# Pass 1 of the RWKV mix: key normalisation folded into the b vector on VectorE, with the two LoRA products issued bank by bank

A Trainium2 kernel in raw Bass, reviewed for correctness before it was run.

## The reference

~~~python
import math
import jax, jax.numpy as jnp
from jax import lax
import numpy as np
D_MODEL = 1024
BATCH = 1
SEQ = 2048
DEPTH = 1
CHUNK = 64
D_MIX = D_MODEL
HEAD_DIM = 64
NORM_EPS = 1e-6
RWKV_WIDTH = D_MIX // 2
RWKV_HEADS = RWKV_WIDTH // HEAD_DIM
DECAY_LORA = 32
ICLR_LORA = 32
GATE_LORA = 96
RWKV_COLS = 3 * RWKV_WIDTH + DECAY_LORA + ICLR_LORA + GATE_LORA
GN_EPS = 64e-5
ATT_WIDTH = D_MIX - RWKV_WIDTH
ATT_Q_HEADS = ATT_WIDTH // HEAD_DIM
ATT_KV_HEADS = 2
ATT_GROUP = ATT_Q_HEADS // ATT_KV_HEADS
WINDOW = 128
WINDOW_CHUNKS = WINDOW // CHUNK
KEY_BAND = WINDOW_CHUNKS * CHUNK
ATT_COLS = (ATT_Q_HEADS + 2 * ATT_KV_HEADS) * HEAD_DIM
IN_COLS = RWKV_COLS + ATT_COLS
REL_BUCKETS = 32
REL_MAX_DIST = 128
NEG_INF = -1e30
N_GROUPS = 4
EXPERTS_PER_GROUP = 8
N_EXPERTS = N_GROUPS * EXPERTS_PER_GROUP
TOP_K = 2
D_EXPERT = D_MODEL // 2
ROW_BLOCK = 128
kernel_name = "hybrid_rwkv7_swa_sink_hmoe_block"
def rms_norm(x, g):
    xf = x.astype(jnp.float32)
    y = xf * lax.rsqrt(jnp.mean(jnp.square(xf), axis=-1, keepdims=True) + NORM_EPS)
    return (y * g.astype(jnp.float32)).astype(x.dtype)
def modulate(h, shift, scale):
    return h * (1 + scale[:, None, :]) + shift[:, None, :]
def t5_bucket(rel):
    half = REL_BUCKETS // 2
    exact = half // 2
    bucket = jnp.where(rel > 0, half, 0)
    n = jnp.abs(rel)
    nf = jnp.maximum(n, 1).astype(jnp.float32)
    large = exact + (jnp.log(nf / exact) / math.log(REL_MAX_DIST / exact) * (half - exact)).astype(jnp.int32)
    large = jnp.minimum(large, half - 1)
    return bucket + jnp.where(n < exact, n, large)
def wkv7_scan(r, w, k, v, a, b):
    Bb, S, H, N = r.shape
    def step(state, inp):
        r_t, w_t, k_t, v_t, a_t, b_t = inp
        sa = jnp.einsum('bhvk,bhk->bhv', state, a_t)
        state = (state * w_t[:, :, None, :] + sa[..., None] * b_t[:, :, None, :]
                 + v_t[..., None] * k_t[:, :, None, :])
        y = jnp.einsum('bhvk,bhk->bhv', state, r_t)
        return state, y
    xs = (jnp.moveaxis(r, 1, 0), jnp.moveaxis(w, 1, 0), jnp.moveaxis(k, 1, 0),
          jnp.moveaxis(v, 1, 0), jnp.moveaxis(a, 1, 0), jnp.moveaxis(b, 1, 0))
    state0 = jnp.zeros((Bb, H, N, N), jnp.float32)
    _, ys = lax.scan(step, state0, xs)
    return jnp.moveaxis(ys, 0, 1)
def rwkv7_time_mix(feat, shift_mix, w0, w2, a0, a2, g2, k_k, k_a, r_k, ln_w, ln_b):
    Bb, S, _ = feat.shape
    H, N, C = RWKV_HEADS, HEAD_DIM, RWKV_WIDTH
    prev = jnp.pad(feat, ((0, 0), (1, 0), (0, 0)))[:, :S]
    feat = feat + (prev - feat) * shift_mix
    r, k, v, w_lo, a_lo, g_lo = jnp.split(
        feat, [C, 2 * C, 3 * C, 3 * C + DECAY_LORA, 3 * C + DECAY_LORA + ICLR_LORA], axis=-1)
    w = -jax.nn.softplus(-(w0 + jnp.tanh(w_lo) @ w2)) - 0.5
    decay = jnp.exp(-jnp.exp(w.astype(jnp.float32)))
    iclr = jax.nn.sigmoid(a0 + a_lo @ a2)
    gate = jax.nn.sigmoid(g_lo) @ g2
    def heads(t):
        return t.reshape(Bb, S, H, N).astype(jnp.float32)
    kk = heads(k * k_k)
    kk = kk / jnp.maximum(jnp.linalg.norm(kk, axis=-1, keepdims=True), 1e-12)
    k = k * (1 + (iclr - 1) * k_a)
    r_h, k_h, v_h, a_h = heads(r), heads(k), heads(v), heads(iclr)
    y = wkv7_scan(r_h, heads(decay), k_h, v_h, -kk, kk * a_h)
    mu = jnp.mean(y, axis=-1, keepdims=True)
    var = jnp.mean(jnp.square(y - mu), axis=-1, keepdims=True)
    y = (y - mu) * lax.rsqrt(var + GN_EPS) * ln_w.reshape(H, N).astype(jnp.float32) \
        + ln_b.reshape(H, N).astype(jnp.float32)
    y = y + jnp.sum(r_h * k_h * r_k.astype(jnp.float32), axis=-1, keepdims=True) * v_h
    return (y.reshape(Bb, S, C) * gate).astype(feat.dtype)
def swa_sink_attention(q, k, v, q_g, k_g, sinks, rel_bias):
    Bb, S = q.shape[0], q.shape[1]
    nC = S // CHUNK
    q = rms_norm(q, q_g).astype(jnp.float32)
    k = rms_norm(k, k_g).astype(jnp.float32)
    v = v.astype(jnp.float32)
    qc = q.reshape(Bb, nC, CHUNK, ATT_KV_HEADS, ATT_GROUP, HEAD_DIM)
    def band(t):
        tc = t.reshape(Bb, nC, CHUNK, ATT_KV_HEADS, HEAD_DIM)
        tp = jnp.pad(tc, ((0, 0), (WINDOW_CHUNKS - 1, 0), (0, 0), (0, 0), (0, 0)))
        return jnp.concatenate([tp[:, j:j + nC] for j in range(WINDOW_CHUNKS)], axis=2)
    kb, vb = band(k), band(v)
    logits = jnp.einsum('bcqhgd,bckhd->bhgcqk', qc, kb) * (HEAD_DIM ** -0.5)
    i = jnp.arange(CHUNK)[:, None]
    j = jnp.arange(KEY_BAND)[None, :]
    rel = j - (WINDOW_CHUNKS - 1) * CHUNK - i
    bias = rel_bias.astype(jnp.float32)[t5_bucket(rel)]
    bias = jnp.transpose(bias, (2, 0, 1)).reshape(ATT_KV_HEADS, ATT_GROUP, 1, CHUNK, KEY_BAND)
    c_idx = jnp.arange(nC)[:, None]
    valid = (c_idx - (WINDOW_CHUNKS - 1) + (jnp.arange(KEY_BAND) // CHUNK)[None, :]) >= 0
    logits = jnp.where(valid[:, None, :], logits + bias, NEG_INF)
    sink = jnp.broadcast_to(
        sinks.astype(jnp.float32).reshape(1, ATT_KV_HEADS, ATT_GROUP, 1, 1, 1),
        logits.shape[:-1] + (1,))
    probs = jax.nn.softmax(jnp.concatenate([logits, sink], axis=-1), axis=-1)[..., :KEY_BAND]
    out = jnp.einsum('bhgcqk,bckhd->bcqhgd', probs, vb)
    return out.reshape(Bb, S, ATT_WIDTH)
def hier_moe(h, grp_w, grp_b, exp_w, exp_b, w1, w3, w2):
    Bb, S, D = h.shape
    T = Bb * S
    ht = h.reshape(T, D)
    grp_logits = (ht @ grp_w + grp_b).astype(jnp.float32)
    grp = jnp.argmax(grp_logits, axis=-1)
    grp_gate = jnp.take_along_axis(jax.nn.softmax(grp_logits, axis=-1), grp[:, None], axis=-1)[:, 0]
    exp_logits = (ht @ exp_w + exp_b).astype(jnp.float32).reshape(T, N_GROUPS, EXPERTS_PER_GROUP)
    exp_logits = jnp.take_along_axis(exp_logits, grp[:, None, None], axis=1)[:, 0]
    top_val, top_idx = lax.top_k(exp_logits, TOP_K)
    top_w = jax.nn.softmax(top_val, axis=-1) * grp_gate[:, None]
    expert = grp[:, None] * EXPERTS_PER_GROUP + top_idx
    A = T * TOP_K
    e_flat = expert.reshape(A)
    tok_flat = jnp.repeat(jnp.arange(T, dtype=jnp.int32), TOP_K)
    w_flat = top_w.reshape(A)
    order = jnp.argsort(e_flat)
    e_sorted = e_flat[order]
    counts = jnp.bincount(e_flat, length=N_EXPERTS)
    padded = (counts + ROW_BLOCK - 1) // ROW_BLOCK * ROW_BLOCK
    pad_end = jnp.cumsum(padded)
    pad_start = pad_end - padded
    start = jnp.cumsum(counts) - counts
    dest = pad_start[e_sorted] + jnp.arange(A) - start[e_sorted]
    n_blocks = -(-(A + N_EXPERTS * (ROW_BLOCK - 1)) // ROW_BLOCK)
    R = n_blocks * ROW_BLOCK
    row_tok = jnp.full((R,), T, jnp.int32).at[dest].set(tok_flat[order])
    row_w = jnp.zeros((R,), jnp.float32).at[dest].set(w_flat[order])
    block_e = jnp.minimum(
        jnp.searchsorted(pad_end, jnp.arange(n_blocks) * ROW_BLOCK, side='right'), N_EXPERTS - 1)
    x_pad = jnp.concatenate([ht, jnp.zeros((1, D), ht.dtype)], axis=0)
    xb = x_pad[row_tok].reshape(n_blocks, ROW_BLOCK, D)
    def expert_block(args):
        xblk, e = args
        return (jax.nn.silu(xblk @ w1[e]) * (xblk @ w3[e])) @ w2[e]
    yb = lax.map(expert_block, (xb, block_e)).reshape(R, D)
    out = jnp.zeros((T + 1, D), h.dtype).at[row_tok].add((yb * row_w[:, None]).astype(h.dtype))
    return out[:T].reshape(Bb, S, D)
def setup_inputs(seed: int = 0) -> dict:
    key = jax.random.key(seed)
    ks = jax.random.split(key, 32)
    L, D, C = DEPTH, D_MODEL, RWKV_WIDTH
    nrm = jax.random.normal
    f32 = jnp.float32
    return {
        "x": nrm(ks[0], (BATCH, SEQ, D), f32),
        "c": nrm(ks[1], (BATCH, D), f32),
        "ada_w": nrm(ks[2], (L, D, 6 * D), f32) * D ** -0.5,
        "ada_b": nrm(ks[3], (L, 6 * D), f32) * 0.02,
        "norm1_g": 1.0 + 0.05 * nrm(ks[4], (L, D), f32),
        "w_in": nrm(ks[5], (L, D, IN_COLS), f32) * D ** -0.5,
        "rwkv_shift_mix": jax.random.uniform(ks[6], (L, RWKV_COLS), f32),
        "rwkv_w0": jax.random.uniform(ks[7], (L, C), f32, minval=-6.0, maxval=1.0),
        "rwkv_w2": nrm(ks[8], (L, DECAY_LORA, C), f32) * 0.1,
        "rwkv_a0": nrm(ks[9], (L, C), f32) * 0.1,
        "rwkv_a2": nrm(ks[10], (L, ICLR_LORA, C), f32) * 0.5 * ICLR_LORA ** -0.5,
        "rwkv_g2": nrm(ks[11], (L, GATE_LORA, C), f32) * GATE_LORA ** -0.5,
        "rwkv_k_k": 0.85 + 0.05 * nrm(ks[12], (L, C), f32),
        "rwkv_k_a": 1.0 + 0.05 * nrm(ks[13], (L, C), f32),
        "rwkv_r_k": 0.1 * nrm(ks[14], (L, RWKV_HEADS, HEAD_DIM), f32),
        "rwkv_ln_w": 1.0 + 0.05 * nrm(ks[15], (L, C), f32),
        "rwkv_ln_b": 0.01 * nrm(ks[16], (L, C), f32),
        "q_norm_g": 1.0 + 0.05 * nrm(ks[17], (L, HEAD_DIM), f32),
        "k_norm_g": 1.0 + 0.05 * nrm(ks[18], (L, HEAD_DIM), f32),
        "attn_sinks": 0.5 * nrm(ks[19], (L, ATT_Q_HEADS), f32),
        "rel_bias": 0.5 * nrm(ks[20], (REL_BUCKETS, ATT_Q_HEADS), f32),
        "w_out": nrm(ks[21], (L, D_MIX, D), f32) * D_MIX ** -0.5,
        "norm2_g": 1.0 + 0.05 * nrm(ks[22], (L, D), f32),
        "router_grp_w": nrm(ks[23], (L, D, N_GROUPS), f32) * D ** -0.5,
        "router_grp_b": 0.01 * nrm(ks[24], (L, N_GROUPS), f32),
        "router_exp_w": nrm(ks[25], (L, D, N_EXPERTS), f32) * D ** -0.5,
        "router_exp_b": 0.01 * nrm(ks[26], (L, N_EXPERTS), f32),
        "exp_w1": nrm(ks[27], (L, N_EXPERTS, D, D_EXPERT), f32) * D ** -0.5,
        "exp_w3": nrm(ks[28], (L, N_EXPERTS, D, D_EXPERT), f32) * D ** -0.5,
        "exp_w2": nrm(ks[29], (L, N_EXPERTS, D_EXPERT, D), f32) * D_EXPERT ** -0.5,
    }
def reference(x, c, ada_w, ada_b, norm1_g, w_in, rwkv_shift_mix, rwkv_w0, rwkv_w2, rwkv_a0,
              rwkv_a2, rwkv_g2, rwkv_k_k, rwkv_k_a, rwkv_r_k, rwkv_ln_w, rwkv_ln_b, q_norm_g,
              k_norm_g, attn_sinks, rel_bias, w_out, norm2_g, router_grp_w, router_grp_b,
              router_exp_w, router_exp_b, exp_w1, exp_w3, exp_w2):
    Bb, S, _ = x.shape
    q_end = RWKV_COLS + ATT_Q_HEADS * HEAD_DIM
    k_end = q_end + ATT_KV_HEADS * HEAD_DIM
    for l in range(DEPTH):
        mod = jax.nn.silu(c) @ ada_w[l] + ada_b[l]
        sh1, sc1, gt1, sh2, sc2, gt2 = jnp.split(mod, 6, axis=-1)
        h = modulate(rms_norm(x, norm1_g[l]), sh1, sc1)
        proj = h @ w_in[l]
        y_rwkv = rwkv7_time_mix(proj[..., :RWKV_COLS], rwkv_shift_mix[l], rwkv_w0[l],
                                rwkv_w2[l], rwkv_a0[l], rwkv_a2[l], rwkv_g2[l], rwkv_k_k[l],
                                rwkv_k_a[l], rwkv_r_k[l], rwkv_ln_w[l], rwkv_ln_b[l])
        q = proj[..., RWKV_COLS:q_end].reshape(Bb, S, ATT_Q_HEADS, HEAD_DIM)
        k = proj[..., q_end:k_end].reshape(Bb, S, ATT_KV_HEADS, HEAD_DIM)
        v = proj[..., k_end:].reshape(Bb, S, ATT_KV_HEADS, HEAD_DIM)
        y_att = swa_sink_attention(q, k, v, q_norm_g[l], k_norm_g[l], attn_sinks[l],
                                   rel_bias).astype(h.dtype)
        y = jnp.concatenate([y_rwkv.astype(h.dtype), y_att], axis=-1) @ w_out[l]
        x = x + gt1[:, None, :] * y
        h2 = modulate(rms_norm(x, norm2_g[l]), sh2, sc2)
        x = x + gt2[:, None, :] * hier_moe(h2, router_grp_w[l], router_grp_b[l], router_exp_w[l],
                                           router_exp_b[l], exp_w1[l], exp_w3[l], exp_w2[l])
    return x
_drawn_inputs = setup_inputs
def setup_inputs(seed=0):
    import zlib
    import numpy as np
    out = dict(_drawn_inputs(seed))
    spreads = {}
    factors = {'rwkv_a0': 2.852,
     'rwkv_ln_b': 17.936,
     'q_norm_g': 6.086,
     'k_norm_g': 5.202,
     'attn_sinks': 64.0,
     'router_grp_b': 15.307,
     'router_exp_b': 3.917,
     'rwkv_ln_w': 2.837}
    for name, (base, spread) in spreads.items():
        noise = np.random.default_rng([zlib.crc32(name.encode()), seed]).standard_normal(out[name].shape)
        drawn = base * np.exp(spread * noise) if base else spread * noise
        out[name] = __import__('jax').numpy.asarray(drawn.astype(out[name].dtype))
    for name, factor in factors.items():
        out[name] = (out[name] * factor).astype(out[name].dtype)
    return out
~~~

## The kernel before

This version passed the check below.

Parts that the change does not touch are left out, as marked.

~~~python
from contextlib import ExitStack
import numpy as np
import concourse.bass as bass
from concourse import mybir
F32 = mybir.dt.float32
I32 = mybir.dt.int32
U32 = mybir.dt.uint32
ALU = mybir.AluOpType
ACT = mybir.ActivationFunctionType
AX = mybir.AxisListType
D = 1024
T = 2048
P = 128
NT = T // P
KD = D // P
CHUNK = 64
HD = 64
C = 512
H = C // HD
CC = C // P
LORA_WA = 64
LORA_G = 96
RW_COLS = 3 * C + LORA_WA + LORA_G
QH, KVH = 8, 2
IN_COLS = RW_COLS + (QH + 2 * KVH) * HD
NF = 3 * CC + 2
LAMBDA = float(np.exp(-0.5))
NEG = -1e30
KEYS = 192
RELS = 192
REL_PITCH = 256
NG, EG, NE, FE = 4, 8, 32, 512
NR = NG + NE
LANES = 4
LR = P // LANES
NB = -(-((2 * T + NE * (LR - 1)) // LR) // LANES)
FULL_BLOCKS = NB - NT
assert FULL_BLOCKS > 0
COLS_PER_TURN = 8
PIECES = 3
PIECE = 4096
NLOAD = PIECES * (NE + LANES - 1)
PIECE_LOADS = (NLOAD - NLOAD // 2, NLOAD // 2)
LEVELS = (1, 2, 4, 8, 16, 32)
ADA_PIECES = (0, 1, 2, 3, 4, 5, 6, 7, 8, 9, 10, 11)
MOD1 = 4
MOD_COLS = {0: ("b1", 0), 1: ("b1", 4), 2: ("s1", 0), 3: ("s1", 4), 6: ("b2", 0), 7: ("b2", 4), 8: ("s2", 0), 9: ("s2", 4)}
MOD_GATES = {4: ("gt1", 0), 5: ("gt1", 512), 10: ("gt2", 0), 11: ("gt2", 512)}
COLS = {}
# ... lines 50 to 54 left out
NCOLS = _at
ROWS = {}
# ... lines 57 to 60 left out
NROWS = _at
CONSTS = {}
# ... lines 63 to 68 left out
NCONST = _at
PK = {}
# ... lines 71 to 75 left out
NPK = _at
def shape_constants():
# ... lines 78 to 83 left out
    put("scan", np.tile((np.arange(C) % CHUNK != 0)[None, :], (P, 1)))
# ... lines 85 to 94 left out
    put("iota_e", np.tile(np.arange(NE)[None], (P, 1)))
    put("group_e", np.tile(np.arange(NE)[None] // EG, (P, 1)))
    put("cand_e", (np.arange(P)[:, None] % NE) == np.arange(NE)[None])
    put("cand", np.stack([np.arange(P) // NE, np.arange(P) % NE, np.arange(P)], 1))
    put("iota_l", np.tile(np.arange(P)[None], (P, 1)))
# ... lines 100 to 114 left out
IN_GROUPS = {"r": ("A0", 0), "k": ("A1", 1), "v": ("A0", 2), "lora": ("A1", 3)}
class Sync:
    def __init__(self, nc, ctx):
        self.nc, self.ctx, self.sems = nc, ctx, {}
    def __getitem__(self, name):
        if name not in self.sems:
            self.sems[name] = self.ctx.enter_context(self.nc.semaphore("s_" + name))
# ... lines 122 to 126 left out
class Banks:
# ... lines 128 to 138 left out
    def wait_free(self, pe, bank, use, t):
        self.sync.wait(pe, f"{self.prefix}{bank}_free", self._nth(bank, use, t))
    def full(self, ins, bank):
        ins.then_inc(self.sync[f"{self.prefix}{bank}_full"], 1)
    def wait_full(self, eng, bank, use, t):
# ... lines 144 to 152 left out
class Arena:
    def __init__(self, tensor, at=0):
        self.tensor, self.at = tensor, at
    def take(self, width):
        a = self.tensor[:, self.at:self.at + width]
        self.at += width
        return a
def split(ap, a):
    return ap.rearrange("p (a b) -> p a b", a=a)
def per_channel(col, n):
    p, k = col.shape
    return col.unsqueeze(2).to_broadcast([p, k, n])
def setup(nc, S, ps, V, ins, dram):
# ... lines 166 to 171 left out
    with nc.Block() as block:
# ... lines 173 to 193 left out
        def _(act):
            act.dma_start(V["rel_bias"][0:32, :], ins["rel_bias"]).then_inc(S["onehot"], 16)
            act.dma_start(V["onehot"][0:32, :], ins["onehot"]).then_inc(S["onehot"], 16)
            act.dma_start(V["x"], dram["x"][0:P, :]).then_inc(S["x"], 16)
            act.dma_start(V["rows"], ins["rows"].to_broadcast([P, NROWS])).then_inc(S["params"], 16)
            act.dma_start(V["w2"][0:32, :], ins["w2"]).then_inc(S["params"], 16)
            act.dma_start(V["w2"][32:64, :], ins["a2"]).then_inc(S["params"], 16)
            act.dma_start(V["g2"][0:LORA_G, :], ins["g2"]).then_inc(S["params"], 16)
            act.wait_ge(S["cols"], 16)
            act.activation(V["csig"], col("c"), ACT.Sigmoid).then_inc(S["csig"], 1)
            act.wait_ge(S["bias_mm"], 1)
            act.activation(V["bias_sb"][0:QH, :], ps[0][0:QH, 0:RELS], ACT.Copy).then_inc(S["bias_copied"], 1)
            act.wait_ge(S["bias_copied"], 1)
            act.dma_start(shifted[:, :, 0:RELS], V["bias_sb"][0:QH, :].unsqueeze(1).to_broadcast([QH, CHUNK, RELS])
                          ).then_inc(S["bias_out"], 16)
            act.wait_ge(S["x"], 16)
# ... lines 210 to 216 left out
        def _(pe):
            pe.wait_ge(S["onehot"], 32)
            pe.matmul(ps[0][0:QH, 0:RELS], V["rel_bias"][0:32, :], V["onehot"][0:32, :],
                      start=True, stop=True).then_inc(S["bias_mm"], 1)
            pe.wait_ge(S["cs"], 2)
            pe.wait_ge(S["consts"], 16)
# ... lines 223 to 231 left out
        @block.gpsimd
        def _(pool):
            pool.memset(V["bias"], NEG).then_inc(S["bias_fill"], 1)
            for name in ("raw", "qkv1", "Pm", "kT"):
                pool.memset(V[name], 0.0)
            pool.memset(V["minus_half"], -0.5)
            pool.memset(V["Pb"], 1.0)
            pool.memset(V["S"], 0.0)
            pool.drain()
            pool.wait_ge(S["msx"], 1)
            pool.tensor_tensor(V["rsx"], V["msx"], V["minus_half"][:, 0:1], ALU.pow).then_inc(S["rsx"], 1)
        @block.vector
        def _(dve):
            dve.wait_ge(S["csig"], 1)
            dve.tensor_tensor(V["cs"], V["csig"], col("c"), ALU.mult).then_inc(S["cs"], 1)
            dve.drain()
            dve.tensor_copy(V["cs32"], per_channel(V["cs"], LR)).then_inc(S["cs"], 1)
            dve.tensor_scalar(V["omka"], col("k_a"), -1.0, 1.0, ALU.mult, ALU.add)
            dve.wait_ge(S["ssx"], 1)
            dve.tensor_scalar(V["msx"], V["ssx"], 1.0 / D, 1e-6, ALU.mult, ALU.add).then_inc(S["msx"], 1)
            dve.wait_ge(S["rsx"], 1)
            dve.tensor_scalar(V["x"], V["x"], V["rsx"][:, 0:1], None, ALU.mult).then_inc(S["xn"], 1)
            for n in range(MOD1):
                dve.wait_ge(S["ada_used"], n + 1)
                dve.tensor_copy(V["mod"][n % 2], ps[2 + n % 2][:, :]).then_inc(S["mod_read"], 1)
                dve.wait_ge(S["mod_T"], n + 1)
                add_cols(dve, V, n, ps[4 + n % 2]).then_inc(S["mod_added"], 1)
            dve.wait_ge(S["consts"], 16)
            dve.tensor_tensor(V["rksel"], per_channel(col("r_k"), 2),
                              V["k"]("headsel").unsqueeze(1).to_broadcast([P, CC, 2]), ALU.mult)
            dve.drain()
            dve.scalar_tensor_tensor(V["s1"], V["s1"], 1.0, col("n1g"), ALU.add, ALU.mult)
def load_ada(eng, S, slots, ins, n):
    eng.dma_start(slots[n % 2].rearrange("p k n -> p (k n)"), ins["ada"][n]).then_inc(S[f"ada_in{n % 2}"], 16)
def mod_rows(pe, out, cs32, piece):
    for kk in range(KD // LANES):
        for j in range(LANES):
# ... lines 269 to 272 left out
def mod_cols(pe, out, rows, every32):
    for i in range(4):
        mm = pe.matmul(out[:, 4 * i:4 * i + 4], rows[:, P * i:P * i + P], every32[:, 0:4], start=True, stop=True)
    return mm
def add_cols(dve, V, n, sums):
# ... lines 278 to 283 left out
def pass1(nc, S, ps, V, W, ins, dram, nt):
    B = Banks(S, "a", USES1, nt, ahead=("xT", "r", "k", "v", "lora", "q", "kv"))
    bank = {b: ps[i] for b, i in BANK1.items()}
    k, col, row, pk = V["k"], V["col"], V["row"], V["pk"]
    ident = k("ident")
    heads4 = lambda h: (64 * (h % 2), h // 2)
    ORDER = (("xT", 1), ("x", 2), ("lora1", 0), ("kk", 0), ("att1", 0), ("in_r1", 1), ("in_r2", 1), ("ew1", 0),
             ("in_k1", 1), ("ev_r", 1), ("ew2", 0), ("in_k2", 1), ("nbc", 0), ("att2", 0), ("in_v1", 1), ("in_v2", 1),
             ("ev_k", 1),
             ("ew3", 0), ("att3_0", 0), ("in_wa", 1),
             ("tok1", 0), ("exp_0", 0), ("in_g", 1), ("ev_v", 1), ("tok2", 0), ("att3_1", 0), ("exp_1", 0),
             ("in_q1", 1), ("att4_0", 0), ("in_q2", 1), ("att5_0", 0), ("ev_lora", 1), ("norm", 2),
             ("att4_1", 0), ("lora0", 1), ("in_kv", 1), ("ev_q", 1), ("att5_1", 0), ("out", 0), ("ev_kv", 1))
    def run(eng, steps):
        def tile(t, parity, front=True, back=True):
            for name, ahead in ORDER:
                if (front if ahead else back) and name in steps:
# ... lines 301 to 305 left out
    with nc.Block() as block:
        @block.sync
        def _(sp):
# ... lines 309 to 313 left out
            def store(t, b):
# ... lines 315 to 318 left out
                if isinstance(t, int) and t == nt - 2:
# ... lines 320 to 323 left out
                    sp.dma_start(W["w_router"], ins["w_router"].rearrange("(k p) n -> p k n", p=P)).then_inc(S["w_out"], 16)
                    sp.dma_start(W["gt1"], ins["gate_b"][:, 0:D].to_broadcast([P, D])).then_inc(S["gate_b"], 16)
            sp.dma_start(dram["xn2"][T:T + 1, :].rearrange("o (a n) -> (o a) n", a=4),
                         V["S"][0:4, :]).then_inc(S["zero_row"], 16)
# ... lines 328 to 331 left out
        def _(pe):
            def xT(n, b):
                S.wait(pe, "xn", n + 1)
                for half, name in enumerate(("T0", "T1")):
                    B.wait_free(pe, name, "xT", n)
                    for i in range(4):
                        c = 4 * half + i
                        mm = pe.transpose(bank[name][:, P * i:P * i + P], V["x"][:, P * c:P * c + P], ident)
                    B.full(mm, name)
            def in_group(g, part):
                name, index = IN_GROUPS[g]
                def go(n, b):
# ... lines 344 to 351 left out
                            mm = pe.matmul(bank[name][0:m, at:at + P], V["w_in"][:, kk, w0:w0 + m], V["hT"][:, kk, :],
                                           start=(kk == 0), stop=(kk == KD - 1))
                    if part == 1:
                        B.full(mm, name)
                return go
            def in_tok(g, name, w0, w, ks=range(KD)):
                def go(n, b):
                    if ks[0] == 0:
                        B.wait_free(pe, name, g, n)
                    for kk in ks:
                        mm = pe.matmul(bank[name][:, 0:w], V["hT"][:, kk, :], V["w_in"][:, kk, w0:w0 + w],
                                       start=(kk == 0), stop=(kk == KD - 1))
                    if ks[-1] == KD - 1:
                        B.full(mm, name)
                return go
            def lora1(t, b):
                S.wait(pe, "lora_in", t + 1)
                B.wait_free(pe, "C0", "zw", t)
                B.wait_free(pe, "C1", "za", t)
                for c in range(CC):
                    zw = pe.matmul(bank["C0"][:, P * c:P * c + P], V["w2"][0:32, P * c:P * c + P], V["tw"][0:32, :],
                                   start=True, stop=True)
                    za = pe.matmul(bank["C1"][:, P * c:P * c + P], V["w2"][32:64, P * c:P * c + P],
                                   V["f"][b][32:64, 3 * CC, :], start=True, stop=True)
                B.full(zw, "C0")
                B.full(za, "C1")
                B.wait_free(pe, "C2", "gate", t)
                S.wait(pe, "ya", t)
                mm = pe.matmul(bank["C2"][:, :], V["sg"][0:LORA_G, :], V["g2"][0:LORA_G, :], start=True, stop=True)
                B.full(mm, "C2")
            def nbc(t, b):
                S.wait(pe, "sq", t + 1)
                B.wait_free(pe, "C0", "nbc", t)
                for c in range(CC):
                    mm = pe.matmul(bank["C0"][:, P * c:P * c + P], k("pairs"), V["sq"][:, P * c:P * c + P],
                                   start=True, stop=True)
                B.full(mm, "C0")
            def tok(uses):
                def go(t, b):
                    S.wait(pe, "ew3", t + 1)
                    src = {"tokA": lambda c: pk["AR_v"][:, c, 0, :], "tokB": lambda c: split(pk["BT"], 4)[:, c, :],
                           "tokK": lambda c: split(pk["KT"], 4)[:, c, :], "tokV": lambda c: V["f"][b][:, 2 * CC + c, :]}
                    for use, name in uses:
                        B.wait_free(pe, name, use, t)
                        for c in range(CC):
                            mm = pe.transpose(bank[name][:, P * c:P * c + P], src[use](c), ident)
                        B.full(mm, name)
                    if uses[0][0] == "tokA":
                        return
                    S.wait(pe, "rk", t + 1)
                    B.wait_free(pe, "C3", "bon", t)
                    for c in range(CC):
                        mm = pe.matmul(bank["C3"][:, 2 * c:2 * c + 2], V["rk"][:, P * c:P * c + P], V["rksel"][:, c, :],
                                       start=True, stop=True)
                    B.full(mm, "C3")
                return go
            def att2(t, b):
                S.wait(pe, "qn", t + 1)
                for name, use, n, base in (("T0", "qT", 4, 0), ("T1", "kT", 2, C)):
                    B.wait_free(pe, name, use, t)
                    for i in range(n):
                        mm = pe.transpose(bank[name][:, P * i:P * i + P], V["qn"][:, base + P * i:base + P * i + P], ident)
                    B.full(mm, name)
            def att3(g):
                def go(t, b):
                    B.wait_read(pe, "T0", "qT", t)
                    B.wait_read(pe, "T1", "kT", t)
                    for i in range(4):
# ... lines 420 to 424 left out
                        mm = pe.matmul(bank[name][:, KEYS * (i // 2):KEYS * (i // 2) + KEYS],
                                       V["qT"][hp:hp + 64, P * c:P * c + P], V["kT_v"][hp:hp + 64, g, :],
                                       start=True, stop=True)
                        if i >= 2:
                            B.full(mm, name)
                return go
            def att4(g):
                def go(t, b):
                    S.wait(pe, "probs", 2 * t + g + 1)
                    for half, name in enumerate(("T0", "T1")):
                        B.wait_free(pe, name, f"P{g}", t)
                        for i in range(2):
                            for part in range(2):
                                mm = pe.transpose(bank[name][:, 256 * i + P * part:256 * i + P * part + P],
                                                  V["Pm_v"][:, 2 * half + i, P * part:P * part + P], ident)
                        B.full(mm, name)
                return go
            def att5(g):
# ... lines 443 to 453 left out
            run(pe, {"xT": xT, **{f"in_{g}{part + 1}": in_group(g, part) for g in "rkv" for part in range(2)},
                     "in_wa": in_group("lora", 0), "in_g": in_group("lora", 1),
                     "in_q1": in_tok("q", "A0", RW_COLS, C, range(0, 4)), "in_q2": in_tok("q", "A0", RW_COLS, C, range(4, KD)),
                     "in_kv": in_tok("kv", "A1", RW_COLS + C, 2 * P), "lora1": lora1, "nbc": nbc,
                     "tok1": tok((("tokA", "T0"), ("tokB", "T1"))), "tok2": tok((("tokK", "T0"), ("tokV", "T1"))),
                     "att2": att2, "att3_0": att3(0), "att3_1": att3(1), "att4_0": att4(0), "att4_1": att4(1),
                     "att5_0": att5(0), "att5_1": att5(1)})
        @block.scalar
        def _(act):
# ... lines 463 to 505 left out
            def kk(t, b):
                S.wait(act, "kkr", t + 1)
                B.wait_full(act, "C3", "bon", t - 1)
                act.activation(V["sq"], V["kk"], ACT.Square).then_inc(S["sq"], 1)
            def ew1(t, b):
                S.wait(act, "ew3", t)
                for name, use, out, bias in (("C0", "zw", "sw", "w0"), ("C1", "za", "sa", "a0")):
                    B.wait_full(act, name, use, t)
                    for c in range(CC):
                        a = act.activation(V[out][:, P * c:P * c + P], bank[name][:, P * c:P * c + P], ACT.Sigmoid,
                                           bias=col(bias)[:, c:c + 1])
                    B.free(a, name)
                S.wait(act, "stored", 16 * t)
                B.wait_full(act, "C2", "gate", t)
                B.free(act.activation(pk["gate"], bank["C2"][:, :], ACT.Copy), "C2")
            def ew2(t, b):
                S.wait(act, "cum", t + 1)
                act.activation(V["Pb_v"][:, :, 1:65], split(V["cum"], 8), ACT.Exp, scale=-LAMBDA)
                act.activation(V["Pinv"], V["cum"], ACT.Exp, scale=LAMBDA).then_inc(S["decay"], 1)
            def tok(use):
# ... lines 526 to 528 left out
                return go
            def att1(t, b):
                act.drain()
                B.wait_read(act, "A1", "kv", t)
# ... lines 533 to 557 left out
            run(act, {"norm": norm, "xT": xT, "ev_r": ev("r"), "ev_k": ev("k"), "ev_v": ev("v"), "ev_lora": ev("lora"),
                      "ev_q": ev_q, "ev_kv": ev_kv, "lora0": lora1, "kk": kk, "ew1": ew1, "ew2": ew2, "tok1": tok("tokA"),
                      "tok2": tok("tokK"), "att1": att1,
                      "att2": att2, "exp_0": att3(0), "exp_1": att3(1), "att4_0": att4(0), "att4_1": att4(1)})
        @block.gpsimd
        def _(pool):
            def norm(n, b):
                if isinstance(n, int) and n >= nt:
                    return
                S.wait(pool, "msx", n + 1)
                pool.tensor_tensor(V["rsx"], V["msx"], V["minus_half"][:, 0:1], ALU.pow).then_inc(S["rsx"], 1)
            def ev(g):
                name, index = IN_GROUPS[g]
                m = LORA_G if g == "lora" else P
                c0, c1 = (12, 14) if g == "lora" else (4 * index, 4 * index + 4)
                def go(n, b):
                    B.wait_read(pool, name, g, n)
                    S.wait(pool, "feat", 4 * n + index)
                    raw = V["raw_v"]
                    pool.tensor_tensor(V["delta"][0:m, 0:c1 - c0, :], raw[0:m, c0:c1, 0:P], raw[0:m, c0:c1, 1:P + 1],
                                       ALU.subtract).then_inc(S["delta"], 1)
                    pool.drain()
                    pool.tensor_copy(raw[0:m, c0:c1, 0:1], raw[0:m, c0:c1, P:P + 1]).then_inc(S["hist"], 1)
                return go
            def att1(t, b):
                S.wait(pool, "ms10", t + 1)
                pool.tensor_tensor(V["rs10"], V["ms10"], V["minus_half"], ALU.pow).then_inc(S["rs10"], 1)
            def ew2(t, b):
                B.wait_read(pool, "C0", "nbc", t)
                pool.tensor_tensor(V["sq"], V["sq"], V["minus_half"][:, 0:1].to_broadcast([P, C]), ALU.pow).then_inc(S["ninv"], 1)
            def ew3(t, b):
                S.wait(pool, "kp", t + 1)
                B.wait_full(pool, "C3", "bon", t - 1)
                pool.tensor_tensor(V["rk"], V["f"][b][:, 0:4, :].rearrange("p c n -> p (c n)"), V["kp"],
                                   ALU.mult).then_inc(S["rk"], 1)
            run(pool, {"norm": norm, "ev_r": ev("r"), "ev_k": ev("k"), "ev_v": ev("v"), "ev_lora": ev("lora"),
                       "att1": att1, "ew2": ew2, "ew3": ew3})
        @block.vector
        def _(dve):
            def norm(n, b):
                if isinstance(n, int) and n >= nt:
                    return
                S.wait(dve, "ssx", n + 1)
                dve.tensor_scalar(V["msx"], V["ssx"], 1.0 / D, 1e-6, ALU.mult, ALU.add).then_inc(S["msx"], 1)
                S.wait(dve, "rsx", n + 1)
                dve.tensor_scalar(V["x"], V["x"], V["rsx"][:, 0:1], None, ALU.mult).then_inc(S["xn"], 1)
            def ev(g):
                name, index = IN_GROUPS[g]
                m = LORA_G if g == "lora" else P
                c0, c1 = (12, 14) if g == "lora" else (4 * index, 4 * index + 4)
                def go(n, b):
                    S.wait(dve, "delta", 4 * n + index + 1)
                    for c in range(c0, c1):
                        i = dve.scalar_tensor_tensor(V["f"][b][0:m, c, :], V["delta"][0:m, c - c0, :],
                                                     col("mix")[0:m, c:c + 1], V["raw_v"][0:m, c, 1:P + 1],
                                                     ALU.mult, ALU.add)
                    i.then_inc(S["feat"], 1)
                return go
            def att1(t, b):
                S.wait(dve, "sqk", t + 1)
                dve.tensor_reduce(V["ms10"], split(V["sqk"], 10), AX.X, ALU.add)
                dve.drain()
                dve.tensor_scalar(V["ms10"], V["ms10"], 1.0 / HD, 1e-6, ALU.mult, ALU.add).then_inc(S["ms10"], 1)
                S.wait(dve, "rs10", t + 1)
                B.wait_full(dve, "T1", "kT", t - 1)
                qk = V["qkv"][b]
                qn = split(V["qn"][:, 0:C], QH)
                kn = V["qn"][:, C:C + 256].rearrange("p (a e n) -> p a e n", a=2, e=2)
                dve.tensor_tensor(qn, split(qk[:, 0:C], QH), per_channel(V["rs10"][:, 0:8], HD), ALU.mult)
                dve.tensor_tensor(split(V["kn"], 2), split(qk[:, C:C + P], 2), per_channel(V["rs10"][:, 8:10], HD), ALU.mult)
                dve.drain()
                dve.tensor_tensor(qn, qn, row("q_g").unsqueeze(1).to_broadcast([P, QH, HD]), ALU.mult)
                kg = row("k_g").unsqueeze(1).to_broadcast([P, 2, HD])
                dve.tensor_tensor(kn[:, :, 0, :], split(V["kn"], 2), kg, ALU.mult)
                dve.tensor_tensor(kn[:, :, 1, :], split(V["kn"], 2), kg, ALU.mult).then_inc(S["qn"], 1)
            def kk(t, b):
                fk = V["f"][b][:, CC:2 * CC, :]
                dve.tensor_tensor(split(V["kk"], CC), fk, per_channel(col("k_k"), P), ALU.mult).then_inc(S["kkr"], 1)
            def ew2(t, b):
                B.wait_read(dve, "C0", "zw", t)
                dve.tensor_tensor_scan(V["cum"], k("scan"), V["sw"], 0.0, ALU.mult, ALU.add).then_inc(S["cum"], 1)
                B.wait_full(dve, "C0", "nbc", t)
                B.free(dve.tensor_scalar(V["sq"], bank["C0"][:, :], 1e-24, None, ALU.max), "C0")
            def ew3(t, b):
                f = V["f"][b]
                S.wait(dve, "ninv", t + 1)
                dve.scalar_tensor_tensor(V["kk"], V["kk"], -1.0, V["sq"], ALU.mult, ALU.mult)
                B.wait_read(dve, "C1", "za", t)
                for c in range(CC):
                    dve.tensor_scalar(V["kp"][:, P * c:P * c + P], V["sa"][:, P * c:P * c + P], col("k_a")[:, c:c + 1],
                                      V["omka"][:, c:c + 1], ALU.mult, ALU.add)
                dve.drain()
                S.wait(dve, "stored", 16 * t)
                dve.scalar_tensor_tensor(V["bb"], V["kk"], -1.0, V["sa"], ALU.mult, ALU.mult)
                dve.tensor_tensor(split(V["kp"], CC), split(V["kp"], CC), f[:, CC:2 * CC, :], ALU.mult).then_inc(S["kp"], 1)
                S.wait(dve, "decay", t + 1)
                Pb, AR = V["Pb_v"], pk["AR_v"]
                q4 = lambda ap: ap.rearrange("p c (q n) -> p c q n", q=2)
                dve.tensor_tensor(q4(AR[:, :, 0, :]), V["kk"].rearrange("p (c q n) -> p c q n", c=CC, q=2),
                                  Pb[:, :, 0:64].rearrange("p (c q) n -> p c q n", q=2), ALU.mult)
                dve.tensor_tensor(q4(AR[:, :, 1, :]), q4(f[:, 0:CC, :]),
                                  Pb[:, :, 1:65].rearrange("p (c q) n -> p c q n", q=2), ALU.mult)
                dve.drain()
                dve.tensor_tensor(pk["BT"], V["bb"], V["Pinv"], ALU.mult)
                dve.tensor_tensor(pk["KT"], V["kp"], V["Pinv"], ALU.mult)
                dve.tensor_copy(pk["PC"].unsqueeze(2), Pb[:, :, 64:65]).then_inc(S["ew3"], 1)
            def tok(use):
                def go(t, b):
                    B.wait_full(dve, "T1", use, t)
                    B.free(dve.tensor_copy(pk[use[3]], bank["T1"][:, :]), "T1")
                    if use == "tokB":
                        return
# ... lines 670 to 699 left out
            def att5(t, b):
                S.wait(dve, "probs", 2 * t + 2)
                dve.tensor_tensor(V["den"], V["sm"], V["es"], ALU.add)
                dve.drain()
                dve.reciprocal(V["den"], V["den"])
                dve.drain()
                S.wait(dve, "pv", 2 * t + 2)
                dve.tensor_tensor(split(pk["ya"], QH), split(bank["C2"][:, :], QH), per_channel(V["den"], HD), ALU.mult).then_inc(S["ya"], 1)
            run(dve, {"norm": norm, "ev_r": ev("r"), "ev_k": ev("k"), "ev_v": ev("v"), "ev_lora": ev("lora"),
                      "att1": att1, "kk": kk, "ew2": ew2, "ew3": ew3, "tok1": tok("tokB"), "tok2": tok("tokV"),
                      "att3_0": att3(0), "att3_1": att3(1), "att4_0": att4(0), "att4_1": att4(1), "att5_1": att5})
def views(nc, ctx):
    total = 53200
    arena = ctx.enter_context(nc.sbuf_tensor("arena", [P, total], F32))
    V = {}
    a = Arena(arena)
    for name, w in (("idx", 2 * NT), ("top_w", 2 * NT), ("s2", KD), ("b2", KD), ("consts", NCONST), ("cols", NCOLS),
                    ("rows", NROWS)):
        V[name] = a.take(w)
    V["keep_end"] = 4 * NT + 2 * KD + P
    V["k"] = lambda n: V["consts"][:, CONSTS[n][0]:CONSTS[n][1]]
    V["col"] = lambda n: V["cols"][:, COLS[n][0]:COLS[n][1]]
    V["row"] = lambda n: V["rows"][:, ROWS[n][0]:ROWS[n][1]]
    for name in ("s1", "b1"):
        V[name] = a.take(KD)
    V["omka"] = a.take(CC)
    V["minus_half"] = a.take(10)
    V["S"] = a.take(CC * HD)
    V["cs32"] = split(a.take(KD * LR), KD)
    V["base_end"] = a.at
    V["bias"] = a.take(QH * KEYS)
    V["bias_v"] = split(V["bias"], QH)
    V["bias_first"] = split(a.take(QH * 64), QH)
    V["rksel"] = split(a.take(2 * CC), CC)
    V["w2"], V["g2"] = a.take(C), a.take(C)
    w_in_at = a.at
    V["w_in"] = split(a.take(KD * IN_COLS), KD)
    V["w_in_at"] = (w_in_at, a.at)
    for name, w in (("raw", NF * (P + 1)), ("qkv0", 768), ("qkv1", 768), ("Pb", 8 * 65), ("kT", 2 * KEYS), ("Pm", 1024)):
        V[name] = a.take(w)
    V["raw_v"], V["kT_v"], V["Pm_v"] = split(V["raw"], NF), split(V["kT"], 2), split(V["Pm"], 4)
    V["Pb_v"] = split(V["Pb"], 8)
    V["qkv"] = [V["qkv0"], V["qkv1"]]
    for name, w in (("x", D), ("junk", D), ("ssx", 1), ("msx", 1), ("rsx", 1)):
        V[name] = a.take(w)
    tail = a.at
    for name, w in (("hT", D), ("delta", C), ("f0", NF * P),
                    ("f1", NF * P), ("tw", P), ("sg", P), ("sw", C), ("sa", C), ("kk", C), ("sq", C), ("cum", C), ("Pinv", C), ("kp", C),
                    ("ms10", 10), ("rs10", 10), ("qn", C + 256), ("kn", P), ("qT", C), ("L", 4 * KEYS), ("negm", 8),
                    ("sd", 8), ("sm", 8), ("es", 8), ("den", 8), ("PT", 1024), ("pk_all", NPK)):
        V[name] = a.take(w)
    V["hT"] = split(V["hT"], KD)
    V["sqk"], V["bb"], V["rk"] = V["junk"][:, 0:640], V["sw"], V["sq"]
    V["f"] = [split(V["f0"], NF), split(V["f1"], NF)]
    V["delta"], V["L"], V["PT"] = split(V["delta"], 4), split(V["L"], 4), split(V["PT"], 4)
# ... lines 755 to 757 left out
    s = Arena(arena, tail)
    V["ada_slots"] = [split(s.take(KD * 512), KD) for _ in range(2)]
    for name, w in (("csig", KD), ("cs", KD), ("onehot", RELS), ("bias_sb", RELS),
                    ("rel_bias", QH), ("mod0", 512), ("mod1", 512)):
        V[name] = s.take(w)
    assert s.at <= total, s.at
    V["mod"] = [V["mod0"], V["mod1"]]
    return V, arena, total
_LV = range(1, len(LEVELS))
# ... lines 767 to 773 left out
def views2(V, arena, total):
    a = Arena(arena, V["base_end"])
    for name, w in (("w_out", KD * D), ("w_router", KD * NR), ("gt1", D), ("pk0", NPK), ("pk1", NPK), ("MT", 4 * CHUNK * H),
# ... lines 777 to 782 left out
                    ("ada0", KD * 512), ("ada1", KD * 512), ("mod0", 512), ("mod1", 512), ("gt2", D)):
        V["2" + name] = a.take(w)
    assert a.at <= total, a.at
    W = {n[1:]: v for n, v in V.items() if n[0] == "2"}
# ... lines 787 to 802 left out
def pass2(nc, S, ps, V, W, ins, dram, nt):
    B = Banks(S, "b", USES2, nt, ahead=sum((USES2[b] for b in ("Z0", "Z1", "X0", "X1", "YE")), ()))
# ... lines 805 to 807 left out
    MT, XX, Z, ET = W["MT"], W["XX"], W["Z"], W["ET"]
    X, XT = (lambda rows, h: XX[rows, h // 4, 0, CHUNK * (h % 4):CHUNK * (h % 4) + CHUNK],
# ... lines 810 to 814 left out
    M_BANKS = (("Z0", "Z1"), ("X0", "X1"))
    MODS = len(ADA_PIECES) - MOD1
# ... lines 817 to 822 left out
    ORDER = (("Z2", 1), ("ss2", -1), ("X2", 1), ("mod0", 1), ("Z3", 1), ("norm2", -1), ("X3", 1), ("mod1", 1), ("h2T", -1), ("Z4", 1), ("h2", -1),
# ... lines 824 to 841 left out
    with nc.Block() as block:
        @block.sync
        def _(sp):
# ... lines 845 to 867 left out
            for n in range(2):
                load_ada(sp, S, W["ada"], ins, MOD1 + n)
            sp.dma_start(W["gt2"], ins["gate_b"][:, D:].to_broadcast([P, D])).then_inc(S["gate_b"], 16)
            run(sp, {**mods(mod), "load": load, "yT": residual, "res1": store_x1, "norm2": store_xn2})
            sp.wait_ge(S["gates_out"], 16)
# ... lines 873 to 875 left out
        def _(pe):
            def wait_pack(n, b):
                S.wait(pe, f"pack{b}", 16 * (n // 2) + 16 if isinstance(n, int) else 8 * (n - b) + 16)
            def M(g):
# ... lines 880 to 897 left out
                return go
            def blocks(name, lhs, rhs, heads, at=0, first=True, last=True):
                if first:
                    pe.sem_inc(S["pe_passed"], 1)
# ... lines 902 to 1122 left out
        def _(pool):
# ... lines 1124 to 1135 left out
            def var(t, b):
                S.wait(pool, "vary", t + 1)
                pool.tensor_tensor(W["rsy"], W["var"], V["minus_half"][:, 0:8], ALU.pow).then_inc(S["rsy"], 1)
            def gn1(t, b):
                B.wait_full(pool, "O1", "yT", t - 1)
                pool.tensor_tensor(split(W["vb"], H), split(W["pk"][b]["V"], H), per_channel(W["pk"][b]["bon"], HD),
                                   ALU.mult).then_inc(S["vb"], 1)
            def norm2(t, b):
                S.wait(pool, "ms2", t + 1)
                pool.tensor_tensor(W["rs2"], W["ms2"], V["minus_half"][:, 0:1], ALU.pow).then_inc(S["rs2"], 1)
            pool.memset(W["g8"], NEG).then_inc(S["g8_fill"], 1)
            run(pool, {"Ma": M(0), "Mb": M(1), **{f"Z{l - 2}": et(l) for l in _LV if l > 2}, "var": var, "gn1": gn1,
                       "ss2": norm2, "x2": et(2)})
        @block.vector
        def _(dve):
# ... lines 1151 to 1290 left out
            def mod(i):
# ... lines 1292 to 1306 left out
                if i == MODS:
                    dve.drain()
                    dve.scalar_tensor_tensor(V["s2"], V["s2"], 1.0, V["col"]("n2g"), ALU.add, ALU.mult).then_inc(S["mod2"], 1)
            dve.memset(W["pre"][:, 0:NE], 0.0)
            dve.wait_ge(S["g8_fill"], 1)
# ... lines 1312 to 1314 left out
SLOT = PIECES * PIECE
FLIGHT = 4
DUMP = LANES * SLOT - 2 * PIECE
def views3(V, arena, total):
    W = {}
# ... lines 1320 to 1365 left out
def experts(nc, S, ps, V, W, ins, dram):
# ... lines 1367 to 1375 left out
    FH = FE // 2
    with nc.Block() as block:
# ... lines 1378 to 1424 left out
        def _(pe):
            pe.wait_ge(S["pre"], 1)
            pe.matmul(ps[0][:, :], k("before"), W["ohs"], start=True, stop=False)
            pe.matmul(ps[0][:, :], k("ones"), W["pre"][:, 0:NT * NE], start=False, stop=True)
            pe.matmul(ps[1][:, 0:NE], k("ones"), W["pre"][:, NT * NE:], start=True, stop=True).then_inc(S["rank"], 1)
            pe.wait_ge(S["diag"], 1)
            pe.matmul(ps[2][:, 0:2 * P], k("ones"), W["diag"], start=True, stop=True)
            pe.matmul(ps[3][0:1, 0:NB], k("ones")[:, 0:1], W["up_to"], start=True, stop=True).then_inc(S["spread"], 1)
            pe.wait_ge(S["hot"], 1)
            for i in range(3):
# ... lines 1435 to 1523 left out
        def _(dve):
# ... lines 1525 to 1596 left out
            do(dve.tensor_scalar(W["val"][:, 6:9], W["val"][:, 6:9], 1.0, None, ALU.max))
            do(dve.tensor_tensor(W["val"][:, 6:9], W["val"][:, 6:9], W["wait0"].to_broadcast([P, 3]), ALU.subtract))
            do(dve.tensor_tensor(W["val"][:, 3:9], W["val"][:, 3:9], W["live"].to_broadcast([P, 6]), ALU.mult))
            dve.tensor_scalar(W["val"][:, 3:6], W["val"][:, 3:6], float(DUMP), None, ALU.add)
            dve.tensor_tensor(W["val"][:, 6:9], W["val"][:, 6:9], W["wait0"].to_broadcast([P, 3]), ALU.add)
            dve.wait_ge(S["spread"], 1)
            cmp3 = split(W["cmp"], 3)
# ... lines 1604 to 1639 left out
            for u in range(2 * NT // COLS_PER_TURN):
# ... lines 1641 to 1648 left out
                dve.drain()
                dve.tensor_tensor(hi, hi, per_channel(W["tok_t"][:, cols], NB + 1), ALU.mult).then_inc(S["entries"], 1)
            dve.wait_ge(S["placed"], 2 * NT // COLS_PER_TURN)
            do(dve.tensor_scalar(W["tokf"], ps[5][:, 0:NB + 1], float(2 * T), W["part"], ALU.add, ALU.add))
# ... lines 1653 to 1721 left out
def program(nc, ins, out, nt=NT, stages=9):
    with ExitStack() as ctx:
        S = Sync(nc, ctx)
        ps = [ctx.enter_context(nc.psum_tensor(f"ps{i}", [P, 512], F32)) for i in range(8)]
        V, arena, total = views(nc, ctx)
        scratch = lambda n, shape, dt=F32: nc.dram_tensor(n, shape, dt, kind="Internal").ap()
# ... lines 1728 to 1731 left out
        W = views2(V, arena, total)
# ... lines 1733 to 1737 left out
        W = views3(V, arena, total)
        experts(nc, S, ps, V, W, ins, dram)
        combine(nc, S, V, W, dram)
def expert_pieces(w1, w3, w2):
    up = np.stack([w.reshape(NE, 2, KD // 2, P, 2, FE // 2) for w in (w1, w3)], 5)
    up = up.transpose(0, 1, 3, 2, 4, 5, 6).reshape(NE, 2, P, PIECE)
    down = w2.reshape(NE, 1, FE // P, P, D).transpose(0, 1, 3, 2, 4).reshape(NE, 1, P, PIECE)
    return np.concatenate([up, down], 1).reshape(NE * PIECES, P, PIECE)
def host_arrays(inputs):
    a = {n: np.asarray(v) for n, v in inputs.items()}
    cols = np.zeros((P, NCOLS), np.float32)
    def col(name, v):
        v = v.reshape(-1)
        lo, hi = COLS[name]
# ... lines 1752 to 1768 left out
def kernel(**inputs):
# ... lines 1770 to 1773 left out
    ins = {n: nc.dram_tensor(n, v.shape, mybir.dt.from_np(v.dtype), kind="ExternalInput").ap() for n, v in arrays.items()}
    out = nc.dram_tensor("out", (T, D), F32, kind="ExternalOutput").ap()
# ... lines 1776 to 1779 left out
~~~

## The change

The removal term uses a = -kk/|kk| and b = iclr·kk/|kk| only in combinations where a per-token, per-head scale on a cancels against its inverse on b. The change therefore keeps a = -kk unnormalised and gives b the whole 1/|kk|². This replaces GpSimd's `pow` and its semaphore hop with one VectorE `reciprocal`, and the sign moves into a precomputed `nk_k`. In `lora1` the decay product fills C0 and signals it before the iclr product starts, so the decay path can begin earlier.

~~~diff
--- before.py
+++ after.py
@@ -246,8 +246,9 @@
             dve.tensor_tensor(V["cs"], V["csig"], col("c"), ALU.mult).then_inc(S["cs"], 1)
             dve.drain()
             dve.tensor_copy(V["cs32"], per_channel(V["cs"], LR)).then_inc(S["cs"], 1)
             dve.tensor_scalar(V["omka"], col("k_a"), -1.0, 1.0, ALU.mult, ALU.add)
+            dve.tensor_scalar(V["nk_k"], col("k_k"), -1.0, None, ALU.mult)
             dve.wait_ge(S["ssx"], 1)
             dve.tensor_scalar(V["msx"], V["ssx"], 1.0 / D, 1e-6, ALU.mult, ALU.add).then_inc(S["msx"], 1)
             dve.wait_ge(S["rsx"], 1)
             dve.tensor_scalar(V["x"], V["x"], V["rsx"][:, 0:1], None, ALU.mult).then_inc(S["xn"], 1)
@@ -366,16 +367,17 @@
                 return go
             def lora1(t, b):
                 S.wait(pe, "lora_in", t + 1)
                 B.wait_free(pe, "C0", "zw", t)
+                for c in range(CC):
+                    mm = pe.matmul(bank["C0"][:, P * c:P * c + P], V["w2"][0:32, P * c:P * c + P], V["tw"][0:32, :],
+                                   start=True, stop=True)
+                B.full(mm, "C0")
                 B.wait_free(pe, "C1", "za", t)
                 for c in range(CC):
-                    zw = pe.matmul(bank["C0"][:, P * c:P * c + P], V["w2"][0:32, P * c:P * c + P], V["tw"][0:32, :],
-                                   start=True, stop=True)
-                    za = pe.matmul(bank["C1"][:, P * c:P * c + P], V["w2"][32:64, P * c:P * c + P],
+                    mm = pe.matmul(bank["C1"][:, P * c:P * c + P], V["w2"][32:64, P * c:P * c + P],
                                    V["f"][b][32:64, 3 * CC, :], start=True, stop=True)
-                B.full(zw, "C0")
-                B.full(za, "C1")
+                B.full(mm, "C1")
                 B.wait_free(pe, "C2", "gate", t)
                 S.wait(pe, "ya", t)
                 mm = pe.matmul(bank["C2"][:, :], V["sg"][0:LORA_G, :], V["g2"][0:LORA_G, :], start=True, stop=True)
                 B.full(mm, "C2")
@@ -581,18 +583,15 @@
                 return go
             def att1(t, b):
                 S.wait(pool, "ms10", t + 1)
                 pool.tensor_tensor(V["rs10"], V["ms10"], V["minus_half"], ALU.pow).then_inc(S["rs10"], 1)
-            def ew2(t, b):
-                B.wait_read(pool, "C0", "nbc", t)
-                pool.tensor_tensor(V["sq"], V["sq"], V["minus_half"][:, 0:1].to_broadcast([P, C]), ALU.pow).then_inc(S["ninv"], 1)
             def ew3(t, b):
                 S.wait(pool, "kp", t + 1)
                 B.wait_full(pool, "C3", "bon", t - 1)
                 pool.tensor_tensor(V["rk"], V["f"][b][:, 0:4, :].rearrange("p c n -> p (c n)"), V["kp"],
                                    ALU.mult).then_inc(S["rk"], 1)
             run(pool, {"norm": norm, "ev_r": ev("r"), "ev_k": ev("k"), "ev_v": ev("v"), "ev_lora": ev("lora"),
-                       "att1": att1, "ew2": ew2, "ew3": ew3})
+                       "att1": att1, "ew3": ew3})
         @block.vector
         def _(dve):
             def norm(n, b):
                 if isinstance(n, int) and n >= nt:
@@ -631,25 +630,25 @@
                 dve.tensor_tensor(kn[:, :, 0, :], split(V["kn"], 2), kg, ALU.mult)
                 dve.tensor_tensor(kn[:, :, 1, :], split(V["kn"], 2), kg, ALU.mult).then_inc(S["qn"], 1)
             def kk(t, b):
                 fk = V["f"][b][:, CC:2 * CC, :]
-                dve.tensor_tensor(split(V["kk"], CC), fk, per_channel(col("k_k"), P), ALU.mult).then_inc(S["kkr"], 1)
+                dve.tensor_tensor(split(V["kk"], CC), fk, per_channel(V["nk_k"], P), ALU.mult).then_inc(S["kkr"], 1)
             def ew2(t, b):
                 B.wait_read(dve, "C0", "zw", t)
                 dve.tensor_tensor_scan(V["cum"], k("scan"), V["sw"], 0.0, ALU.mult, ALU.add).then_inc(S["cum"], 1)
                 B.wait_full(dve, "C0", "nbc", t)
                 B.free(dve.tensor_scalar(V["sq"], bank["C0"][:, :], 1e-24, None, ALU.max), "C0")
             def ew3(t, b):
                 f = V["f"][b]
-                S.wait(dve, "ninv", t + 1)
-                dve.scalar_tensor_tensor(V["kk"], V["kk"], -1.0, V["sq"], ALU.mult, ALU.mult)
                 B.wait_read(dve, "C1", "za", t)
+                dve.reciprocal(V["sq"], V["sq"])
+                dve.scalar_tensor_tensor(V["bb"], V["kk"], -1.0, V["sa"], ALU.mult, ALU.mult)
                 for c in range(CC):
                     dve.tensor_scalar(V["kp"][:, P * c:P * c + P], V["sa"][:, P * c:P * c + P], col("k_a")[:, c:c + 1],
                                       V["omka"][:, c:c + 1], ALU.mult, ALU.add)
                 dve.drain()
                 S.wait(dve, "stored", 16 * t)
-                dve.scalar_tensor_tensor(V["bb"], V["kk"], -1.0, V["sa"], ALU.mult, ALU.mult)
+                dve.tensor_tensor(V["bb"], V["bb"], V["sq"], ALU.mult)
                 dve.tensor_tensor(split(V["kp"], CC), split(V["kp"], CC), f[:, CC:2 * CC, :], ALU.mult).then_inc(S["kp"], 1)
                 S.wait(dve, "decay", t + 1)
                 Pb, AR = V["Pb_v"], pk["AR_v"]
                 q4 = lambda ap: ap.rearrange("p c (q n) -> p c q n", q=2)
@@ -721,9 +720,9 @@
     V["col"] = lambda n: V["cols"][:, COLS[n][0]:COLS[n][1]]
     V["row"] = lambda n: V["rows"][:, ROWS[n][0]:ROWS[n][1]]
     for name in ("s1", "b1"):
         V[name] = a.take(KD)
-    V["omka"] = a.take(CC)
+    V["omka"], V["nk_k"] = a.take(CC), a.take(CC)
     V["minus_half"] = a.take(10)
     V["S"] = a.take(CC * HD)
     V["cs32"] = split(a.take(KD * LR), KD)
     V["base_end"] = a.at
~~~

## The check

The check is the build for the chip, then a run in the instruction-level simulator with its race detector on. The run must end, and the outputs must be finite and agree with the reference within bounds. The ways it can end:

A. it passes
B. a data race: two accesses to the same memory (SBUF, PSUM or DRAM) that nothing orders, a PSUM bank conflict among them
C. a semaphore race: a wait that different increments can meet, or an increment or clear that is not ordered with a wait and can change what the wait sees
D. deadlock or hang: instructions wait on each other for ever, whether the build finds the cycle, the simulator stops, or the run times out
E. NaN or inf turns up in an output or on the way
F. wrong values: finite, but they differ from the reference by more than the check allows
G. a read of memory that was never written or still holds another tile's data, or an access out of bounds
H. the build refuses the kernel: no space, an operand or instruction that the hardware rules do not allow, or a check of the builder such as low-precision accumulation
I. the chip stops the program with an error

## The review, before the run

**Algebra and numerics.** Before, A carried -kk·n^-½ and B carried kk·sa·n^-½. Now A carries -kk and B carries kk·sa/n. Scaling a_i by s_i and b_j by 1/s_j turns AB into s_i/s_j·AB, scales the solved u_i by s_i, and cancels in R·B·u and in the state update. Norms within a head should be of similar size across tokens, so fp32 suffers little. The 1e-24 floor on n matches the reference's 1e-12 floor on the norm. Safe.

**`nk_k`.** It is written in `setup` after `csig`, which implies that `cols` has landed, like `omka`. It is read in another Block. Its shape [P, 4] suits `per_channel`. Safe.

**Space.** `base_end` moves by 4 floats, and `views` and `views2` shift together. My count of `views` is roughly 51,000 of 53,200, with some widths hidden. A small risk remains.

**PE `lora1`.** C0 gets four matmuls and one `full`, then C1 gets the same. Full and free counts per trip are unchanged. The wait on C1 only moves later, so no new cycle appears.

**`ninv`.** Its increment and its wait both go. No remaining line shown uses it.

**`rk`, which aliases `sq`.** GpSimd writes it after `S.wait(pool, "kp", t + 1)`. The last `sq` read, `bb*sq`, precedes the `kp` instruction that increments, and VectorE completes in order. ACT's next Square waits for C3 `bon`. Safe.

**`kk`.** VectorE writes it in step `kk`. The drain in `att1` comes before its use in `ew3`. ACT's Square is covered through `sq`, `nbc` and C0 full. Safe.

**`bb`, which aliases `sw`.** The first `bb` write now comes before the drain in `ew3`. Earlier, a drain stood between the scan's read of `sw` and this write. Now it is a same-engine write after read, ordered only by program order. It is less worrying than the next point, but looser than before.

**`sq` on VectorE.** This place deserves the least trust. `ew2` ends with `B.free(dve.tensor_scalar(V["sq"], bank["C0"][:, :], 1e-24, None, ALU.max), "C0")`. `ew3` now begins with `B.wait_read(dve, "C1", "za", t)` and `dve.reciprocal(V["sq"], V["sq"])`.

- Before, GpSimd took the value after `B.wait_read(pool, "C0", "nbc", t)`, which waits on the semaphore that the `tensor_scalar` increments. VectorE then waited on `ninv`. Both hops are gone and no drain replaces them.
- In ORDER, the only VectorE step between `ew2` and `ew3` is `ev_k`, which is four `scalar_tensor_tensor` instructions and no drain. It is an ahead step, so in a tile run with only the back half the two `sq` instructions are adjacent.
- The C1 wait is met by ACT's `ew1` sigmoid, long before `sq` is written.
- The `delta` wait inside `ev_k` leads through GpSimd and ACT's A1 copy to PE's `in_k2`, which precedes `nbc`. No link passes through this C0 free.
- The drain inside `ew3` comes after the `reciprocal`. It protects `bb*sq` but not the `reciprocal`'s own read.

The Trainium skill's VectorE page says that the pipeline flush between operations does not make a same-engine read-after-write safe without a semaphore, and that stale tails were measured. It also says one intervening operation hid the effect on silicon, but a detector that follows only semaphores and drains would not credit that.

The rest of this kernel drains every such pair it shows: `ms10`, `qn`, `den` before its `reciprocal`, and `cs` before `cs32`. ACT's `att1` drains although other ACT instructions lie in between. That habit suggests the detector demands it. The missing order is a `dve.drain()` or `B.wait_read(dve, "C0", "nbc", t)` before the `reciprocal`.

If the simulator instead treats VectorE as strictly ordered, the values are right and the version passes.

A 0.23, B 0.69, C 0.01, D 0.01, E 0.01, F 0.02, G 0.01, H 0.02, I 0.00

Forecast: B.

## The result

The version failed with a data race.

~~~text
RaceCondition: Single-core race (core 0)
READ(arena) without proper synchronization with prior op WRITE(arena) which is DVE instruction #46, but this READ is only synchronized with DVE instructions through #45.
Prior Instruction I-6584 : DVE TensorScalarPtr wait:S[s_aC0_full]>=2 out=[dt.float32@arena_set+41054:[[53200, 128], [1, 512]]] in=[dt.float32@ps4_set:[[512, 128], [1, 512]], 0.000000000000000000000001] op0=AluOpType.max reverse0=False op1=AluOpType.bypass reverse1=False apply_transpose=False is_tensor_scalar_addr=False is_scalar_tensor_tensor=False is_tensor_tensor_scan=False negate_second_output=False  update:S[s_aC0_free]++1
Current Instruction I-6591 : DVE Reciprocal wait:S[s_aC1_free]>=1 out=[dt.float32@arena_set+41054:[[53200, 128], [1, 512]]] in=[dt.float32@arena_set+41054:[[53200, 128], [1, 512]]] 
~~~

## The repair

A later version passed the same check. Against the failing version:

~~~diff
--- before.py
+++ after.py
@@ -631,22 +631,23 @@
                 dve.tensor_tensor(kn[:, :, 1, :], split(V["kn"], 2), kg, ALU.mult).then_inc(S["qn"], 1)
             def kk(t, b):
                 fk = V["f"][b][:, CC:2 * CC, :]
                 dve.tensor_tensor(split(V["kk"], CC), fk, per_channel(V["nk_k"], P), ALU.mult).then_inc(S["kkr"], 1)
             def ew2(t, b):
                 B.wait_read(dve, "C0", "zw", t)
                 dve.tensor_tensor_scan(V["cum"], k("scan"), V["sw"], 0.0, ALU.mult, ALU.add).then_inc(S["cum"], 1)
                 B.wait_full(dve, "C0", "nbc", t)
                 B.free(dve.tensor_scalar(V["sq"], bank["C0"][:, :], 1e-24, None, ALU.max), "C0")
+                dve.drain()
+                dve.reciprocal(V["sq"], V["sq"])
             def ew3(t, b):
                 f = V["f"][b]
                 B.wait_read(dve, "C1", "za", t)
-                dve.reciprocal(V["sq"], V["sq"])
                 dve.scalar_tensor_tensor(V["bb"], V["kk"], -1.0, V["sa"], ALU.mult, ALU.mult)
                 for c in range(CC):
                     dve.tensor_scalar(V["kp"][:, P * c:P * c + P], V["sa"][:, P * c:P * c + P], col("k_a")[:, c:c + 1],
                                       V["omka"][:, c:c + 1], ALU.mult, ALU.add)
                 dve.drain()
                 S.wait(dve, "stored", 16 * t)
                 dve.tensor_tensor(V["bb"], V["bb"], V["sq"], ALU.mult)
                 dve.tensor_tensor(split(V["kp"], CC), split(V["kp"], CC), f[:, CC:2 * CC, :], ALU.mult).then_inc(S["kp"], 1)
                 S.wait(dve, "decay", t + 1)
~~~

## Which parts matter

Each of these was run through the same check:

- only the part of the repair at lines 640 to 640 (from `def ew3(t, b):`) of the failing version: failed with a data race, as before
- only the part of the repair at lines 643 to 643 (from `dve.reciprocal(V["sq"], V["sq"])`) of the failing version: failed with a data race ("RaceCondition: Single-core race (core 0) / WRITE(arena) without proper synchronization with prior op READ(arena) which is DVE instruction #910, but this WRITE is only synchronized with DVE instructions through #906. / Prior Instruction I-8086 : DVE TensorScalarPtr wait:S[s_aC0_free]>=61 out=[dt.float32@arena_set+41566:[[53200, 128], [1, 512]]] in=[dt.float32@arena_set+208:[[53200, 128], [1, 512]], 0, dt.float32@arena_set+39518:[[53200, 128], [1, 512]]] op0=AluOpType.mult reverse0=False op1=AluOpType.add reverse1=False apply_transpose=False is_tensor_scal")

## Why

**The fault.** `ew2` ends with `B.free(dve.tensor_scalar(V["sq"], bank["C0"][:, :], 1e-24, None, ALU.max), "C0")`. `ew3` then begins with `B.wait_read(dve, "C1", "za", t)` and `dve.reciprocal(V["sq"], V["sq"])`. Both run on VectorE, and nothing that VectorE waits on between them follows from the first one finishing.

Before the change, GpSimd took `sq` after `B.wait_read(pool, "C0", "nbc", t)`, and VectorE came back through `S.wait(dve, "ninv", t + 1)`. The change removed both hops and put no drain in their place.

**How the message arises.** The prior instruction is the `max`: it reads `ps4`, writes `arena+41054` and increments `s_aC0_free`. The current one is the `reciprocal`, reading and writing `arena+41054`. Its wait, `s_aC1_free>=1`, is the `za` wait, which ACT's sigmoid in `ew1` meets. `s_aC0_full>=2` and `s_aC1_free>=1` are the `nbc` and `za` values of the first tile.

The `max` is DVE #46, so #45 is taken to be the scan just before it. That fits the code. ACT's `ew2` waits on `cum`, ACT's `ev_k` comes later, GpSimd waits for that copy, and VectorE's `ev_k` waits on `delta`. This link reaches the scan and misses the `max`.

**A second race.** The run with only the line 643 part has no `reciprocal` of `sq` and still fails. The prior READ, #910, is the scan: it writes `arena+41566` (`cum`) and reads `arena+39518`. From `sq` at 41054 and widths of 512, 39518 is `sw`. `bb` is the same memory, and the change moved its first write above the drain in `ew3`. The writing instruction is not printed, but that `bb` write fits.

The numbers point to a tile run with only its back half. After the last drain in `att1` there are three `tensor_tensor` instructions, then the scan. That makes #907 to #909 and #910, with order known through #906. No `ev_r` stands between. With no `ev_k` either, no `delta` wait orders the scan. In earlier tiles the `delta` link did, which explains why this race shows so late. `s_aC0_free>=61` equals 4·15+1, the last of 16 tiles if C0 has four uses per tile. The list of uses is not printed.

**The repair.** It adds `dve.drain()` at the end of `ew2` and moves the `reciprocal` behind it. The drain makes VectorE finish the scan and the `max` first, so it cures both races and does not merely silence the check. The drain already in `ew3` orders the moved `reciprocal` before `dve.tensor_tensor(V["bb"], V["bb"], V["sq"], ALU.mult)`.

Neither part passes alone. The line 640 part keeps both reciprocals, and the second has no order after the first. By the code it would also turn 1/n back into n. Its report is given only as a race "as before". The line 643 part leaves the `bb` race.

These runs do not isolate the drain. A single `dve.drain()` at the end of `ew2`, or before the `reciprocal` in `ew3`, should be enough: not run. `B.wait_read(dve, "C0", "nbc", t)` before the `reciprocal` should also serve, if reaching #46 covers earlier DVE instructions: not run.

The `lora1` regrouping, `nk_k` and the new algebra stayed in the passing version, so they are not the cause.

## On a chip

The `sq` race could do harm: the Trainium skill's VectorE page reports stale tails when one Vector instruction reads what the one just before it wrote with no semaphore between, and no effect once another Vector instruction stood between. By the code the two `sq` instructions are adjacent only in a tile run with its back half alone, since `ev_k` separates them elsewhere, so any damage is likeliest there. The stale tail was measured with a copy of only the end of the written tile, while the `reciprocal` reads all 512 columns, a case the page does not give; no chip run is shown. For the write of `bb` over `sw`, nothing shown says whether a chip would go wrong.

## The review in hindsight

The review was right. What decided it was asking what each remaining wait covers: "The C1 wait is met by ACT's `ew1` sigmoid, long before `sq` is written", together with the finding that the `delta` chain does not pass through the C0 free. It named the exact instruction pair and a drain as the missing order.

One real flaw: it called the early `bb` write over `sw` "less worrying than the next point" and did not trace it. The line 643 run shows a race that fits that pair. The review had already seen that a back-only tile drops `ev_k`. Applied to the scan and `bb`, the same observation shows that the `cum` to `delta` link disappears and only program order is left. It therefore found one of two races and noted the other as a loosening.

## What to carry to other kernels

When work moves from another engine onto the engine that produced its input, the semaphore hops that go away may also have been the order between the two instructions. Put a drain or a wait on the producer's own semaphore there, because this race detector did not accept program order on VectorE for a read after a write nor, if the unprinted writer in the line 643 run is the `bb` write, for a write after a read. When an instruction moves above a drain, recheck its buffer's aliases. Check the last trip of a pipelined loop separately, since the steps that supplied an order by accident may be absent there.
